# Last expert's tail: the weight loads, the read-back of the accumulated rows, and the order of bias, split and sum steps around the "rest" block

A Trainium2 kernel in Tile, reviewed for correctness before it was run.

## The reference

~~~python
import math
import jax, jax.numpy as jnp
from jax import lax
import numpy as np
D_MODEL = 1024
BATCH = 1
SEQ = 512
DEPTH = 1
D_A = D_MODEL
CONV_A_WIDTH = 3
N_POOL_GROUPS = 4
POOL_GROUP_DIM = D_MODEL // N_POOL_GROUPS
POOL_WINDOWS = (2, 4, 8, 16)
D_C = D_MODEL
CONV_C_WIDTH = 31
N_BRANCHES = 3
IN_SPLITS = (D_A, D_A, D_A, D_MODEL, D_C, D_C, N_BRANCHES * D_MODEL)
D_IN = sum(IN_SPLITS)
N_EXPERTS = 32
TOP_K = 4
D_FF = D_MODEL
SWIGLU_LIMIT = 7.0
SWIGLU_ALPHA = 1.702
EXPERT_BLOCK = 128
LN_EPS = 1e-5
DEEPNORM_ALPHA = (2.0 * DEPTH) ** 0.25
DEEPNORM_BETA = (8.0 * DEPTH) ** -0.25
kernel_name = "hybrid_gated_conv_pool_conformer_moe_deepnorm"
def layer_norm(x, g, b):
    xf = x.astype(jnp.float32)
    mu = jnp.mean(xf, axis=-1, keepdims=True)
    var = jnp.mean(jnp.square(xf - mu), axis=-1, keepdims=True)
    y = (xf - mu) * lax.rsqrt(var + LN_EPS) * g.astype(jnp.float32) + b.astype(jnp.float32)
    return y.astype(x.dtype)
def causal_dwconv(u, w):
    k, c = w.shape
    return lax.conv_general_dilated(
        u, w[:, None, :].astype(u.dtype), window_strides=(1,), padding=[(k - 1, 0)],
        dimension_numbers=("NWC", "WIO", "NWC"), feature_group_count=c)
def causal_multiscale_pool(p):
    bsz, s, _ = p.shape
    pg = p.reshape(bsz, s, N_POOL_GROUPS, POOL_GROUP_DIM).astype(jnp.float32)
    csp = jnp.pad(jnp.cumsum(pg, axis=1), ((0, 0), (1, 0), (0, 0), (0, 0)))
    t = jnp.arange(s)
    outs = []
    for g, w in enumerate(POOL_WINDOWS):
        c = csp[:, :, g]
        upper = c[:, 1:]
        lower = jnp.pad(c, ((0, 0), (w - 1, 0), (0, 0)))[:, :s]
        cnt = jnp.minimum(t + 1, w).astype(jnp.float32)[None, :, None]
        outs.append((upper - lower) / cnt)
    pooled = jnp.stack(outs, axis=2)
    return pooled - pg
def token_mixer(x, w_in, b_in, conv_a, w_out_a, w_pool, scale_pool,
                conv_c, conv_c_b, ln_c_g, ln_c_b, w_out_c, b_out_c, w_o):
    bsz, s, d = x.shape
    z = jnp.einsum("bsd,de->bse", x, w_in) + b_in
    idx = np.cumsum(IN_SPLITS)[:-1].tolist()
    gb_a, gc_a, h_a, p_in, glu_a, glu_b, gate_logits = jnp.split(z, idx, axis=-1)
    u_a = causal_dwconv(gc_a * h_a, conv_a)
    y_a = jnp.einsum("bsc,cd->bsd", gb_a * u_a, w_out_a)
    pooled = causal_multiscale_pool(p_in).astype(x.dtype)
    y_b = jnp.einsum("bsgc,gce->bsge", pooled, w_pool).reshape(bsz, s, d) * scale_pool
    v = glu_a * jax.nn.sigmoid(glu_b)
    v = causal_dwconv(v, conv_c) + conv_c_b
    v = jax.nn.silu(layer_norm(v, ln_c_g, ln_c_b))
    y_c = jnp.einsum("bsc,cd->bsd", v, w_out_c) + b_out_c
    g = jax.nn.sigmoid(gate_logits).reshape(bsz, s, N_BRANCHES, d)
    merged = g[:, :, 0] * y_a + g[:, :, 1] * y_b + g[:, :, 2] * y_c
    return jnp.einsum("bsd,de->bse", merged, w_o)
def moe_ffn(x2, w_router, b_router, w_gu, b_gu, w_down, b_down):
    t_tok, d = x2.shape
    logits = jnp.einsum("td,de->te", x2, w_router).astype(jnp.float32) + b_router.astype(jnp.float32)
    top_vals, top_idx = lax.top_k(logits, TOP_K)
    gates = jax.nn.softmax(top_vals, axis=-1)
    n_assign = t_tok * TOP_K
    flat_e = top_idx.reshape(n_assign)
    order = jnp.argsort(flat_e)
    sorted_e = flat_e[order]
    sorted_tok = (order // TOP_K).astype(jnp.int32)
    sorted_gate = gates.reshape(n_assign)[order]
    counts = jnp.bincount(flat_e, length=N_EXPERTS)
    blocks_per_e = (counts + EXPERT_BLOCK - 1) // EXPERT_BLOCK
    blk_end = jnp.cumsum(blocks_per_e)
    blk_start = blk_end - blocks_per_e
    grp_start = jnp.cumsum(counts) - counts
    rank = jnp.arange(n_assign) - grp_start[sorted_e]
    dest = blk_start[sorted_e] * EXPERT_BLOCK + rank
    n_blocks = -(-n_assign // EXPERT_BLOCK) + N_EXPERTS
    n_slots = n_blocks * EXPERT_BLOCK
    slot_tok = jnp.full((n_slots,), t_tok, jnp.int32).at[dest].set(sorted_tok)
    slot_gate = jnp.zeros((n_slots,), jnp.float32).at[dest].set(sorted_gate)
    block_e = jnp.minimum(jnp.searchsorted(blk_end, jnp.arange(n_blocks), side="right"),
                          N_EXPERTS - 1).astype(jnp.int32)
    x_pad = jnp.concatenate([x2, jnp.zeros((1, d), x2.dtype)], axis=0)
    def expert_block(args):
        tok, e = args
        xb = x_pad[tok]
        h = xb @ w_gu[e] + b_gu[e]
        gate = jnp.minimum(h[:, 0::2], SWIGLU_LIMIT)
        up = jnp.clip(h[:, 1::2], -SWIGLU_LIMIT, SWIGLU_LIMIT)
        act = (up + 1.0) * (gate * jax.nn.sigmoid(SWIGLU_ALPHA * gate))
        return act @ w_down[e] + b_down[e]
    y_blocks = lax.map(expert_block, (slot_tok.reshape(n_blocks, EXPERT_BLOCK), block_e))
    y = y_blocks.reshape(n_slots, d).astype(jnp.float32) * slot_gate[:, None]
    out = jax.ops.segment_sum(y, slot_tok, num_segments=t_tok + 1)[:t_tok]
    return out.astype(x2.dtype)
def setup_inputs(seed: int = 0) -> dict:
    key = jax.random.key(seed)
    ks = jax.random.split(key, 24)
    f32 = jnp.float32
    nrm = lambda k, shape, scale: jax.random.normal(k, shape, f32) * scale
    L = DEPTH
    return {
        "x": jax.random.normal(ks[0], (BATCH, SEQ, D_MODEL), f32),
        "w_in": nrm(ks[1], (L, D_MODEL, D_IN), D_MODEL ** -0.5),
        "b_in": nrm(ks[2], (L, D_IN), 0.02),
        "conv_a": nrm(ks[3], (L, CONV_A_WIDTH, D_A), CONV_A_WIDTH ** -0.5),
        "w_out_a": nrm(ks[4], (L, D_A, D_MODEL), D_A ** -0.5),
        "w_pool": nrm(ks[5], (L, N_POOL_GROUPS, POOL_GROUP_DIM, POOL_GROUP_DIM), POOL_GROUP_DIM ** -0.5),
        "scale_pool": 1.0 + nrm(ks[6], (L, D_MODEL), 0.1),
        "conv_c": nrm(ks[7], (L, CONV_C_WIDTH, D_C), CONV_C_WIDTH ** -0.5),
        "conv_c_b": nrm(ks[8], (L, D_C), 0.02),
        "ln_c_g": 1.0 + nrm(ks[9], (L, D_C), 0.05),
        "ln_c_b": nrm(ks[10], (L, D_C), 0.02),
        "w_out_c": nrm(ks[11], (L, D_C, D_MODEL), D_C ** -0.5),
        "b_out_c": nrm(ks[12], (L, D_MODEL), 0.02),
        "w_o": nrm(ks[13], (L, D_MODEL, D_MODEL), D_MODEL ** -0.5 * DEEPNORM_BETA),
        "ln1_g": 1.0 + nrm(ks[14], (L, D_MODEL), 0.05),
        "ln1_b": nrm(ks[15], (L, D_MODEL), 0.02),
        "w_router": nrm(ks[16], (L, D_MODEL, N_EXPERTS), D_MODEL ** -0.5),
        "b_router": nrm(ks[17], (L, N_EXPERTS), 0.01),
        "w_gu": nrm(ks[18], (L, N_EXPERTS, D_MODEL, 2 * D_FF), D_MODEL ** -0.5),
        "b_gu": nrm(ks[19], (L, N_EXPERTS, 2 * D_FF), 0.02),
        "w_down": nrm(ks[20], (L, N_EXPERTS, D_FF, D_MODEL), D_FF ** -0.5 * DEEPNORM_BETA),
        "b_down": nrm(ks[21], (L, N_EXPERTS, D_MODEL), 0.02),
        "ln2_g": 1.0 + nrm(ks[22], (L, D_MODEL), 0.05),
        "ln2_b": nrm(ks[23], (L, D_MODEL), 0.02),
    }
def reference(x, w_in, b_in, conv_a, w_out_a, w_pool, scale_pool, conv_c, conv_c_b,
              ln_c_g, ln_c_b, w_out_c, b_out_c, w_o, ln1_g, ln1_b, w_router, b_router,
              w_gu, b_gu, w_down, b_down, ln2_g, ln2_b):
    bsz, s, d = x.shape
    for l in range(DEPTH):
        h = token_mixer(x, w_in[l], b_in[l], conv_a[l], w_out_a[l], w_pool[l], scale_pool[l],
                        conv_c[l], conv_c_b[l], ln_c_g[l], ln_c_b[l], w_out_c[l], b_out_c[l], w_o[l])
        x = layer_norm(DEEPNORM_ALPHA * x + h, ln1_g[l], ln1_b[l])
        m = moe_ffn(x.reshape(bsz * s, d), w_router[l], b_router[l], w_gu[l], b_gu[l],
                    w_down[l], b_down[l]).reshape(bsz, s, d)
        x = layer_norm(DEEPNORM_ALPHA * x + m, ln2_g[l], ln2_b[l])
    return x
_drawn_inputs = setup_inputs
def setup_inputs(seed=0):
    import zlib
    import numpy as np
    out = dict(_drawn_inputs(seed))
    spreads = {}
    factors = {'b_in': 3.296,
     'conv_c_b': 3.571,
     'ln_c_g': 3.163,
     'ln_c_b': 7.553,
     'b_out_c': 4.187,
     'b_router': 3.761,
     'b_gu': 8.0,
     'b_down': 6.435,
     'ln2_b': 2.913}
    for name, (base, spread) in spreads.items():
        noise = np.random.default_rng([zlib.crc32(name.encode()), seed]).standard_normal(out[name].shape)
        drawn = base * np.exp(spread * noise) if base else spread * noise
        out[name] = __import__('jax').numpy.asarray(drawn.astype(out[name].dtype))
    for name, factor in factors.items():
        out[name] = (out[name] * factor).astype(out[name].dtype)
    return out
~~~

## The kernel before

This version passed the check below.

Parts that the change does not touch are left out, as marked.

~~~python
import math
from collections import deque
from contextlib import ExitStack
import concourse.bass as bass
import concourse.tile as tile
from concourse import mybir
from concourse._compat import with_exitstack
F32 = mybir.dt.float32
F32R = mybir.dt.float32r
BF = mybir.dt.bfloat16
I32 = mybir.dt.int32
U32 = mybir.dt.uint32
AF = mybir.ActivationFunctionType
OP = mybir.AluOpType
AX = mybir.AxisListType
PSUM = bass.MemoryType.PSUM
ENG = mybir.EngineType
D = 1024
T = 512
KT = D // 128
NT = T // 128
E = 32
TOPK = 4
ALPHA = 2.0 ** 0.25
EPS = 1e-5
LIMIT = 7.0
SWA = 1.702
@with_exitstack
def hybrid_kernel(ctx, tc, x, w_in, b_in, conv_a, w_out_a, w_pool, scale_pool, conv_c, conv_c_b,
                  ln_c_g, ln_c_b, w_out_c, b_out_c, w_o, ln1_g, ln1_b, w_router, b_router,
                  w_gu, b_gu, w_down, b_down, ln2_g, ln2_b, out, dbg=None):
    nc = tc.nc
    dbg = dbg or {}
# ... lines 34 to 37 left out
    consts = ctx.enter_context(tc.tile_pool(name="consts", bufs=1))
    wA = ctx.enter_context(tc.tile_pool(name="wA", bufs=4))
    mixB_cm = tc.tile_pool(name="mixB", bufs=1, side="right")
    mixA_cm = tc.tile_pool(name="mixA", bufs=1, side="right")
    split_cm = tc.tile_pool(name="split", bufs=3, side="right")
    ps_cm = tc.tile_pool(name="psm", bufs=1, space=PSUM)
# ... lines 44 to 48 left out
    ident = consts.tile([128, 128], F32, name="ident")
    jp = mixA.tile([128, 128], F32, name="jp")
    nc.gpsimd.iota(jp, pattern=[[1, 128]], base=0, channel_multiplier=-1,
                   allow_small_or_imprecise_dtypes=True)
    nc.vector.tensor_scalar(ident, jp, 0.0, None, op0=OP.is_equal)
    warm = mixA.tile([128, 1], F32, name="warm")
# ... lines 55 to 57 left out
    for t in range(NT):
        xt_ = split.tile([128, D], F32, name="xk", tag="wh" if t % 2 else "wl")
        nc.sync.dma_start(xt_, x2[t * 128:(t + 1) * 128, :])
        xk.append(xt_)
    def cols(w, c0, n=256):
        return w.rearrange("(k p) e -> p k e", p=128)[:, :, c0:c0 + n]
    SEC = {n: i * D for i, n in enumerate(("gb", "gc", "h", "p", "ga", "glb", "g0", "g1", "g2"))}
# ... lines 65 to 89 left out
    def load_next():
        if njob[0] < len(jobs):
            key, src = jobs[njob[0]]
            njob[0] += 1
            if key[0] == "bg":
                t_ = wA.tile([96, 2 * D], F32, name="bgraw", tag="w")
                for q in range(3):
                    nc.sync.dma_start(t_[32 * q:32 * q + 32, :], b_gu[0])
            else:
                t_ = wA.tile([128, 8, 256], F32, name="w", tag="w")
                if njob[0] == 1:
                    nc.sync.dma_start(t_[:, 0:4, 0:128], src[:, 0:4, 0:128])
                    nc.sync.dma_start(t_[:, 4:8, 0:128], src[:, 4:8, 0:128])
                else:
                    nc.sync.dma_start(t_, src)
            chunks[key] = t_
    load_next()
    praw = mixA.tile([128, 4, 128], F32, name="praw")
    nc.vector.memset(praw, 0.0)
    ca_rows = conv_a[0].rearrange("k (c p) -> (k c) p", p=128)
    cc_rows = conv_c[0].rearrange("k (c p) -> (k c) p", p=128)
    nc.sync.dma_start(praw[0:72, 0, :], b_in[0].rearrange("(c p) -> c p", p=128))
    r0 = 72
    pcol = {"b_in": 0}
    for nm, v in (("conv_c_b", conv_c_b), ("ln_c_g", ln_c_g), ("ln_c_b", ln_c_b),
                  ("b_out_c", b_out_c), ("scale_pool", scale_pool)):
        nc.sync.dma_start(praw[r0:r0 + 8, 0, :], v[0].rearrange("(c p) -> c p", p=128))
        pcol[nm] = r0
        r0 += 8
    nc.sync.dma_start(praw[:, 1, :], cc_rows[0:128, :])
    nc.sync.dma_start(praw[0:120, 2, :], cc_rows[128:248, :])
    nc.sync.dma_start(praw[0:24, 3, :], ca_rows)
    pcol["conv_c"] = 128
    pcol["conv_a"] = 384
    nc.sync.dma_start(chunks["glb", 0][:, :, 128:256], jobs[0][1][:, :, 128:256])
    for _ in range(3):
        load_next()
    wp = psm.tile([128, 4, 128], F32, name="acc", tag="acc", bufs=5)
    for j in range(NWARM):
        nc.tensor.transpose(wp[:, j % 4, :], ident, ident)
    prm = mixA.tile([128, 512], F32, name="prm")
    XHt = mixA.tile([128, KT, T], F32R, name="xh")
    XLt = mixA.tile([128, KT, T], F32R, name="xl")
    XH = [XHt[:, k, :] for k in range(KT)]
    XL = [XLt[:, k, :] for k in range(KT)]
    for t in range(NT):
        ts = slice(t * 128, (t + 1) * 128)
        for kk in range(0, KT, 4):
            p_ = psm.tile([128, 4, 128], F32, name="acc", tag="acc", bufs=5)
# ... lines 139 to 147 left out
    onesm = mixA.tile([128, 128], F32, name="onesm")
    nc.vector.memset(onesm, 1.0 / D)
    rcnt = mixA.tile([128, 4, 16], F32, name="rcnt")
    tcol = mixA.tile([128, 16], F32, name="tcol")
    nc.gpsimd.iota(tcol, pattern=[[1, 16]], base=1, channel_multiplier=0,
                   allow_small_or_imprecise_dtypes=True)
    for g in range(4):
        nc.vector.tensor_scalar(rcnt[:, g, :], tcol, float(2 << g), None, op0=OP.min)
    nc.vector.reciprocal(rcnt, rcnt)
    identb = consts.tile([128, 128], BF, name="identb")
    nc.vector.tensor_copy(identb, ident)
    identr = consts.tile([128, 128], F32R, name="identr")
    nc.vector.tensor_copy(identr, ident)
    def tmp(name):
        return mixA.tile([128, T], F32, name=name, tag="t", bufs=7)
    def slotb(name, dt=F32):
        return mixB.tile([128, T], dt, name=name, tag="b", bufs=20)
    def slotu(name, dt=F32R):
        return mixA.tile([128, T], dt, name=name, tag="u", bufs=16)
# ... lines 167 to 170 left out
    CC, UAH, UAL, M = {}, {}, {}, {}
    PLH, PLL = {}, {}
    SH, SL = {}, {}
    MH, ML = {}, {}
# ... lines 175 to 186 left out
    def post_ga(c, ps):
        v = mixA.tile([128, 30 + T], F32, name="v", tag="v", bufs=5)
# ... lines 189 to 198 left out
        def addsum():
            if c == 0:
                st["sum"] = mixA.tile([128, T], F32, name="csum", tag="csum")
# ... lines 202 to 219 left out
    def ln_tasks():
        def mean():
            pm = psm.tile([128, T], F32, name="stat", tag="stat", bufs=1)
            nc.tensor.matmul(pm, onesm, st["sum"], start=True, stop=True)
            st["pm"] = pm
        bg.append((None, 2))
        bg.append((0.0, mean))
        bg.append((None, 1))
        def center(c):
            def f():
# ... lines 230 to 232 left out
                if c == 0:
                    st["sq"] = mixA.tile([128, T], F32, name="csq", tag="csum")
# ... lines 235 to 240 left out
        def var():
            pv = psm.tile([128, T], F32, name="stat", tag="stat", bufs=1)
            nc.tensor.matmul(pv, onesm, st["sq"], start=True, stop=True)
            st["pv"] = pv
        bg.append((None, 3))
        bg.append((0.0, var))
        bg.append((None, 1))
        def rstd():
            a = tmp("va")
            nc.vector.tensor_scalar(a, st["pv"], EPS, None, op0=OP.add)
            y = mixA.tile([128, T], F32, name="rstd")
# ... lines 252 to 283 left out
    def post_h(c, ps):
        u = mixA.tile([128, 2 + T], F32, name="u", tag="ut", bufs=2)
# ... lines 286 to 309 left out
    def post_p(c, ps):
        g = c // 2
        w = 2 << g
        pt = mixA.tile([128, 16 + T], F32, name="pt", tag="pt", bufs=2)
        nc.gpsimd.memset(pt[:, 0:16], 0.0)
        nc.scalar.activation(pt[:, 16:], ps, AF.Identity, bias=bin_("p", c))
        def f():
            s = pt
            for l in range(g + 1):
                sh = 1 << l
                lo = 2 * sh - 1
                n = mixA.tile([128, 16 + T], F32, name="pw", tag="pw", bufs=2)
# ... lines 322 to 342 left out
    def wo_split(n, a, pool, tags):
        ch = chunks["wo", n]
        if tags:
            h_, l_ = (pool.tile([128, 4, 256], F32R, name="oh", tag=g) for g in tags)
        else:
            h_, l_ = pool.tile([128, 2, 4, 256], F32R, name="ohl", tag="wb2").rearrange("p a k e -> a p k e")
# ... lines 349 to 371 left out
    def do_split(i):
# ... lines 373 to 387 left out
        h_ = split.tile([128, nk, 128], F32R, name="wh", tag="wh")
        l_ = split.tile([128, nk, 128], F32R, name="wl", tag="wl")
# ... lines 390 to 397 left out
    RHS = {"ya": (UAH, UAL), "yb": (PLH, PLL), "yc": (SH, SL)}
    def do_mm(i):
        kind, c, _ = steps[i]
        h_, l_ = wsp.pop(i)
        ps = psm.tile([128, T], F32, name="acc", tag="acc", bufs=5)
# ... lines 403 to 406 left out
        rh, rl = RHS.get(kind, (XH, XL))
        n = len(ks)
        if i == 0:
            for a, b, m in ((h_, rh, 0), (h_, rl, 1), (l_, rh, 2)):
# ... lines 411 to 413 left out
        for j, k in enumerate(ks):
            nc.tensor.matmul(ps, h_[:, j, :], rh[k], start=j == 0, stop=False)
            nc.tensor.matmul(ps, h_[:, j, :], rl[k], start=False, stop=False)
            nc.tensor.matmul(ps, l_[:, j, :], rh[k], start=False, stop=j == n - 1)
        return ps
    AHEAD = 2
    hold = [0]
    for i in range(min(AHEAD, len(steps))):
        do_split(i)
    for i, (kind, c, post) in enumerate(steps):
        if i + AHEAD < len(steps):
            do_split(i + AHEAD)
        else:
            wo_split(0, i + AHEAD - len(steps), split, ("wh", "wl"))
        if kind == "p" and c == 0:
            bg.append((None, 1))
# ... lines 430 to 452 left out
        if i == 0:
            pp = psm.tile([128, 512], F32, name="acc", tag="acc", bufs=5)
# ... lines 455 to 478 left out
    rt = ctx.enter_context(tc.tile_pool(name="rt", bufs=1, reuse_waits="tile"))
    wT = ctx.enter_context(tc.tile_pool(name="wT", bufs=4, reuse_waits="tile"))
    wB1, wB2 = (ctx.enter_context(tc.tile_pool(name=n, bufs=4, reuse_waits="tile")) for n in ("wB1", "wB2"))
    tok_cm = tc.tile_pool(name="tok", bufs=1, reuse_waits="tile")
    tok = tok_cm.__enter__()
    psf_cm = tc.tile_pool(name="psf", bufs=1, space=PSUM, reuse_waits="tile")
    psf = psf_cm.__enter__()
    ln = tok
    R01, R23, gb1, misc = [wT.tile([128, 2, D], F32, name="tk", tag="wt") for _ in range(4)]
    zrow = gb1[:, 0, :]
    misc = misc.rearrange("p a d -> p (a d)")
    jp = ln.tile([128, 128], F32, name="jp2")
    onesm = ln.tile([128, 128], F32, name="onesd")
    wr, wc = (misc[:, 256 * i:256 * i + 256].rearrange("p (k e) -> p k e", k=KT) for i in range(2))
    lraw = ln.tile([16, 128], F32, name="lraw")
    R = [(R01, R23)[t // 2][:, t % 2, :] for t in range(NT)]
    nc.sync.dma_start(lraw[0:8, :], ln1_g[0].rearrange("(c p) -> c p", p=128))
    nc.sync.dma_start(lraw[8:16, :], ln1_b[0].rearrange("(c p) -> c p", p=128))
    nc.sync.dma_start(wr, w_router[0].rearrange("(k p) e -> p k e", p=128))
    brb = ln.tile([128, E], F32, name="brb")
    nc.sync.dma_start(brb, row_bcast(b_router[0], E))
    for t in range(NT):
        nc.sync.dma_start(R[t], x2[t * 128:(t + 1) * 128, :])
    wjobs = []
    for e in range(E):
        for k in range(KT):
            wjobs.append((("gu", e, k), w_gu[0, e, k * 128:(k + 1) * 128, :]))
        for j in range(4):
            wjobs.append((("dn", e, j), w_down[0, e, j * 256:(j + 1) * 256, :].rearrange("(k p) d -> p k d", p=128)))
    W = {}
    wn = [0]
    wpools = [(wB1, "wb1")] * 4 + [(wA, "w")] * 3 + [(wB2, "wb2")] * 2 + [(wA, "w")] + [(wB2, "wb2")] * 2
    RING = 12 + NB3 + 4
    lds, held = [], []
    def wload(n):
        for _ in range(n):
            if wn[0] >= len(wjobs):
                return
            key, src = wjobs[wn[0]]
            pool, tag = wpools[wn[0] % RING]
            shp = [128, 2 * D] if key[0] == "gu" else [128, 2, D]
            t_ = pool.tile(shp, F32, name="w", tag=tag)
            def ld(t_=t_, src=src):
                i = nc.sync.dma_start(t_, src).ins
                if len(lds) >= PACE:
                    tc.add_manual_dep(i, lds[-PACE].name, mybir.DependencyInfo(
                        mybir.DependencyClass.Sync, mybir.DependencyReason.DATA), reason="a few loads under way at a time")
                lds.append(i)
            held.append(ld) if wn[0] >= len(wjobs) - HELD else ld()
            W[key] = t_
            wn[0] += 1
    nc.gpsimd.iota(jp, pattern=[[1, 128]], base=0, channel_multiplier=-1, allow_small_or_imprecise_dtypes=True)
    je = ln.tile([96, E], F32, name="je")
    nc.gpsimd.iota(je, pattern=[[1, E]], base=0, channel_multiplier=-1, allow_small_or_imprecise_dtypes=True)
    pi = ln.tile([128, 5], I32, name="pi")
    nc.gpsimd.iota(pi[:, 0:1], pattern=[[0, 1]], base=0, channel_multiplier=1)
    iote = ln.tile([128, E], F32, name="iote")
    nc.gpsimd.iota(iote, pattern=[[1, E]], base=0, channel_multiplier=0, allow_small_or_imprecise_dtypes=True)
    iots = rt.tile([128, 192], F32, name="iots")
    nc.gpsimd.iota(iots, pattern=[[1, 192]], base=1, channel_multiplier=0, allow_small_or_imprecise_dtypes=True)
    jr = misc[0:64, 1024:1280]
    for u in range(2):
        n = 2 << u
        nc.gpsimd.iota(jr[:, 128 * u:128 * u + 128].rearrange("p (a b) -> p a b", a=n), pattern=[[0, n], [1, 128 // n]],
                       base=0, channel_multiplier=-1, allow_small_or_imprecise_dtypes=True)
    nc.gpsimd.memset(onesm, 1.0 / D)
    NTOK = T + 128
    x1d = tc.dram_tile([NTOK, D], F32, name="x1d")
    accd = tc.dram_tile([NTOK, D], F32, name="accd")
    repm = rt.tile([64, 2, 128], BF, name="repm")
    before = ln.tile([128, 128], BF, name="before")
    ones = ln.tile([128, 128], BF, name="ones")
    sel = rt.tile([96, E], BF, name="sel")
    bgp = rt.tile([96, 2 * D], BF, name="bgp")
    aux = rt.tile([128, NT, E, 6], BF, name="aux")
    cst = rt.tile([128, 3, 3], F32, name="cst")
    kk = rt.tile([128, 3], F32, name="kk")
    def consts_a():
# ... lines 557 to 559 left out
        jf = ln.tile([96, 3, E], F32, name="jf")
# ... lines 561 to 564 left out
    def consts_b():
# ... lines 566 to 570 left out
        pf = ln.tile([128, 5], F32, name="pf")
# ... lines 572 to 581 left out
    def bias_parts(step):
        lo = 32 * step
        if step == 0:
            st["bt"] = split.tile([96, 2 * D], BF, name="bt", tag="wh")
# ... lines 586 to 592 left out
    def wo_mm(n, t, mid=None):
        ts = slice(t * 128, (t + 1) * 128)
        ps = psf.tile([128, 256], F32, name="acc", tag="acc", bufs=3)
        for k in range(KT):
            if k == 4 and mid:
                mid()
            h_, l_ = hs[n, k // 4]
            nc.tensor.matmul(ps, MH[k][:, ts], h_[:, k % 4, :], start=k == 0, stop=False)
            nc.tensor.matmul(ps, ML[k][:, ts], h_[:, k % 4, :], start=False, stop=False)
            nc.tensor.matmul(ps, MH[k][:, ts], l_[:, k % 4, :], start=False, stop=k == KT - 1)
        sl = R[t][:, n * 256:(n + 1) * 256]
        nc.vector.scalar_tensor_tensor(sl, sl, ALPHA, ps, op0=OP.mult, op1=OP.add)
        if n == 0:
            bst[t] = ln.tile([128, 4, 6], F32, name="bst", bufs=4)
# ... lines 607 to 609 left out
    posa = rt.tile([128, NT, E], F32, name="posa")
    cnt = rt.tile([1, E], I32, name="cnt")
    cnx = rt.tile([1, E], I32, name="cnx")
    cmx = rt.tile([1, 1], I32, name="cmx")
    offx = rt.tile([128, E], F32, name="offx")
    lnc = ln.tile([128, 16], F32, name="lnc")
    wsum = ln.tile([128, 2, E], F32, name="wsum")
    v8 = ln.tile([128, NT, 8], F32, name="v8")
    oh = misc[:, 512:1024].rearrange("p (t j e) -> p t j e", t=NT, j=TOPK)
    gd = ln.tile([128, NT, E], F32, name="gd")
    def router_prep(step):
        if step == 0:
            lps = psf.tile([128, 16], F32, name="lnp", tag="rtp", bufs=2)
# ... lines 623 to 628 left out
        else:
            mp = psf.tile([128, 2, E], F32, name="wmean", tag="rtp", bufs=2)
            nc.tensor.matmul(mp, onesm, wsum, start=True, stop=True)
            nc.vector.scalar_tensor_tensor(brb, mp[:, 1, :], float(D), brb, op0=OP.mult, op1=OP.add)
            nc.vector.tensor_tensor(wc, wc, mp[:, 0:1, :].to_broadcast([128, KT, E]), op=OP.subtract)
    def rsq_a(mv, pool):
        q = pool.tile([128, 4], F32, name="rsq", bufs=2)
# ... lines 636 to 644 left out
    def ln_a(t):
        mv = ln.tile([128, 2], F32, name="mv", bufs=2)
# ... lines 647 to 667 left out
    def tr_r(t, k0, n=4):
        p_ = psf.tile([128, n, 128], F32, name="rtp", tag="rtp", bufs=2)
# ... lines 670 to 676 left out
    def lg_mm(t, k0, n=4):
        xt_ = RT.pop((t, k0))
        if not LP:
            LP.append(psf.tile([128, NT, 2, E], F32, name="lg", tag="lg", bufs=1))
# ... lines 681 to 683 left out
    def route_a(t):
        rs = Q[t][0][:, 1:2]
        lg = ln.tile([128, E], F32, name="lgs", bufs=2)
        nc.vector.scalar_tensor_tensor(lg, LP[0][:, t, 0, :], rs, brb, op0=OP.mult, op1=OP.add)
        nc.vector.scalar_tensor_tensor(lg, LP[0][:, t, 1, :], rs, lg, op0=OP.mult, op1=OP.add)
        i8 = ln.tile([128, 8], U32, name="i8", bufs=2)
# ... lines 690 to 692 left out
        mb = ln.tile([128, E], BF, name=f"mb{t}")
        nc.vector.tensor_reduce(mb, oh[:, t].rearrange("p j e -> p e j"), axis=AX.X, op=OP.max)
        MK[t] = mb
    def route_b(t):
        pp_ = psf.tile([128, 2, E], F32, name="pos", tag="pos", bufs=1)
        for q in range(t):
            nc.tensor.matmul(pp_[:, 0, :], ones, MK[q], start=q == 0, stop=False)
        nc.tensor.matmul(pp_[:, 0, :], before, MK[t], start=t == 0, stop=True)
        if t == NT - 1:
            for q in range(NT):
# ... lines 703 to 709 left out
    def gates():
        d = ln.tile([128, NT, TOPK], F32, name="gdif")
        nc.vector.tensor_tensor(d, v8[:, :, 0:TOPK], v8[:, :, 0:1].to_broadcast([128, NT, TOPK]), op=OP.subtract)
        ex = ln.tile([128, NT, TOPK], F32, name="gex")
        nc.scalar.activation(ex, d, AF.Exp)
        nc.scalar.activation(wrm, wrm, AF.Sigmoid)
        sm = ln.tile([128, NT], F32, name="gsum")
# ... lines 717 to 722 left out
        gr = ln.tile([128, NT, E], F32, name="gr")
# ... lines 724 to 726 left out
    wrm = ln.tile([128, 1], F32, name="wrm")
# ... lines 728 to 739 left out
    wo_mm(0, 1)
    nc.sync.dma_start(x1d[T:, :], zrow)
    nc.sync.dma_start(accd[T:, :], zrow)
    split_wo(2)
    wo_mm(0, 2, mid=lambda: router_prep(0))
# ... lines 745 to 785 left out
    moe = ctx.enter_context(tc.tile_pool(name="moe", bufs=1, side="right", reuse_waits="tile"))
    wB3 = ctx.enter_context(tc.tile_pool(name="wB3", bufs=NB3, side="right", reuse_waits="tile"))
# ... lines 788 to 798 left out
    XGb = [moe.tile([128, D], F32, name=f"xg{q}") for q in range(2)]
# ... lines 800 to 807 left out
    def prep_s(e):
        S = moe.tile([128, NT, 192], BF, name="S", bufs=2)
# ... lines 810 to 812 left out
    def finish_idx(ix, sums, c, k):
        p, n = sums.shape[0], sums.shape[1:-1]
        m = math.prod(n)
        f = moe.tile([128, m, 3], F32, name=f"ixf{m}", bufs=2)[0:p]
        r = moe.tile([128, m], F32, name=f"ixr{m}", bufs=2)[0:p]
        if len(n) == 1:
            nc.vector.tensor_mul(f, sums, c)
        else:
            nc.vector.tensor_mul(f.rearrange("p (g u) c -> p g u c", u=n[1]), sums, c)
        nc.vector.tensor_reduce(r, f, axis=AX.X, op=OP.add)
        if len(n) == 1:
            nc.vector.tensor_add(ix, r, k)
        else:
# ... lines 826 to 832 left out
    def pool_count(e):
        return nc.values_load(cnt[0:1, e:e + 1], engines=[ENG.Pool], min_val=0, max_val=T)
    def by_rows(e, f, many=True):
        n = pool_count(e)
        def pick(lo, hi):
# ... lines 838 to 845 left out
    IX, GA = slice(0, 3), slice(3, 6)
    def prep_a(e, cs=slice(0, 6)):
        S = SL_[e]
        ip = pse.tile([64, 3, 6], F32, name="ip", tag="tr")
# ... lines 850 to 852 left out
        if e not in EV:
            EV[e] = moe.tile([64, 3, 6], BF, name="ev", bufs=LEAD)
            IXF[e] = moe.tile([64, 1], I32, name="ixw", bufs=LEAD)
            IXH[e] = moe.tile([64, 1], I32, name="ixh", bufs=LEAD + 2)
            IDX[e] = moe.tile([128, 6], I32, name="ix", bufs=LEAD + 2)
            GATE[e] = moe.tile([128, 6], F32, name="ga", bufs=LEAD + 2)
# ... lines 859 to 863 left out
    def more_sums(ev, cs, us=(0, 1)):
        G = ev.shape[1]
        ip = pse.tile([128, G, len(us), 6], F32, name="ipr", tag="tr")
        for g in range(G):
            for i, u in enumerate(us):
                nc.tensor.matmul(ip[:, g, i, cs], repm[:, u, :], ev[:, g, cs], start=True, stop=True)
        return ip
    def prep_b(e, cs=slice(0, 6)):
# ... lines 872 to 891 left out
    def prep_6(e):
        XG6[e] = [moe.tile([128, D // 2], F32, name="xg6", bufs=2) for _ in range(2)]
        by_more(pool_count(e), lambda g, u: gather(XG6[e][g - 1][:, 0:D >> u], x1rows[u], IDX[e][:, 2 * g + u - 1:2 * g + u]))
    def transp4(src, n=4):
        p_ = pse.tile([128, n, 128], F32, name="tr", tag="tr")
# ... lines 897 to 899 left out
    def prep_t(e):
        xg = XGb[e % 2]
        p_ = pse.tile([128, KT, 64], F32, name="trx", tag="tr")
        for k in range(KT):
            nc.tensor.transpose(p_[:, k, :], xg[0:64, k * 128:(k + 1) * 128], ident[0:64, 0:64])
        XT[e] = moe.tile([128, KT, 64], F32, name="xt", bufs=2)
        nc.scalar.activation(XT[e], p_, AF.Copy)
    UNITS = [("gu", k, a) for k in range(4) for a in range(2)]
    UNITS += [("gu", k, 0) for k in range(4, 8)] + [("gu", k, 1) for k in range(4, 8)]
    UNITS += [("dn", k, 0) for k in range(KT)]
    NU = len(UNITS)
    LAST = [("gu", k, a) for k in range(KT) for a in range(2)] + UNITS[16:]
    def act_chunk(a, h):
        g = moe.tile([128, 256], F32, name="ag", bufs=2)
        s = moe.tile([128, 256], F32, name="as", bufs=2)
# ... lines 915 to 920 left out
    class Group:
# ... lines 922 to 928 left out
        def gu_bias(self, hp, b):
            for i in range(self.n):
                c = 512 * (self.n * b + i)
                nc.tensor.matmul(self.part(hp, i), self.sel, bgp[:, c:c + 512], start=True, stop=False)
        def gu_mm(self, hp, b, k, x, start, stop):
            for i in range(self.n):
# ... lines 935 to 941 left out
    class More(Group):
# ... lines 943 to 950 left out
        def gu(self):
# ... lines 952 to 954 left out
            for b in range(4 // self.n):
                hp = pse.tile([128, 512], F32, name="gu6", tag="tr")
                self.gu_bias(hp, b)
                for k in range(KT):
                    i = k // j_
                    self.gu_mm(hp, b, k, xT[:, k % j_, self.m * i:self.m * i + self.m], False, k == KT - 1)
                act_chunk(self.p[:, 0, 256 * b:256 * b + 256], hp)
        def down(self):
            aT = self.blocks(self.p[:, 1, :])
            nc.scalar.activation(aT, self.transp(self.p[:, 0, :]), AF.Copy)
            dp = pse.tile([128, self.w], F32, name="dp6", tag="tr")
# ... lines 966 to 970 left out
    def gu_unit(e, j):
        kind, k, a = (UNITS if e < E - 1 else LAST)[j]
        if k == 0:
            HP[e, a] = pse.tile([128, 512], F32, name="gu", tag="gu", bufs=4)
            MAIN[e].gu_bias(HP[e, a], a)
        MAIN[e].gu_mm(HP[e, a], a, k, XT[e][:, k, :], False, k == KT - 1)
    def act(e, a):
        if a == 0:
            ACT_[e] = moe2.tile([128, 2, 256], F32, name="aa")
        act_chunk(ACT_[e][:, a, :], HP.pop((e, a)))
    def act_t(e, a):
        if a == 0:
            AT[e] = moe2.tile([128, 4, 128], F32, name="at")
        p_ = transp4(lambda j: ACT_[e][:, a, j * 128:(j + 1) * 128], 2)
        nc.scalar.activation(AT[e][:, 2 * a:2 * a + 2, :], p_, AF.Copy)
    def dn_unit(e, j):
        k = UNITS[j][1]
        if k == 0:
            DP[e] = pse.tile([128, 512], F32, name="dn", tag="dn")
        MAIN[e].dn_mm(DP[e], k, AT[e])
    def finish(e):
        y = moe.tile([128, 512], F32, name="y", bufs=2)
# ... lines 993 to 999 left out
    ENGS = [ENG.PE, ENG.Activation, ENG.DVE, ENG.Pool]
    psf_cm.__exit__(None, None, None)
    pse = ctx.enter_context(tc.tile_pool(name="pse", bufs=2, space=PSUM, reuse_waits="tile"))
# ... lines 1003 to 1014 left out
    wrm2 = moe.tile([128, 1], F32, name="wrm2")
# ... lines 1016 to 1020 left out
    MAIN, MORE = {}, {}
    def branch_gu(e, rv):
        xg = XG6.pop(e)
        pa = [moe.tile([128, 2, 512], F32, name="pa6", bufs=2) for _ in range(2)]
        for g in (1, 2):
            for u in (1, 2):
                c = 2 * g + u - 1
                MORE[e, g, u] = More(e, u, IDX[e][:, c:c + 1], GATE[e][:, c:c + 1], xg[g - 1], pa[g - 1])
        by_more(rv, lambda g, u: MORE[e, g, u].gu(), f"gu_{e}")
        hint(f"dn_{e}", rv)
        wload(8)
    def branch_dn(e, rv):
        by_more(rv, lambda g, u: MORE.pop((e, g, u)).down(), f"dn_{e}")
    nring = [len(wjobs)]
    def ring(shape, dt, name):
        pool, tag = wpools[nring[0] % RING]
        nring[0] += 1
        return pool.tile(shape, dt, name=name, tag=tag)
    FT, FS, GW, FP, LT = [], [], [], [[None, None] for _ in range(NT)], {}
    def last_loads():
        GW.extend(ring([128, 2 * D], F32, "gw") for _ in range(3))
        FS.extend(ring([128, 2, D], F32R, "fs") for _ in range(4))
        FT.extend(GW[q].rearrange("p (t d) -> p t d", t=2) for q in range(2))
        load_sum(nc.sync)
        for q in range(3):
            nc.sync.dma_start(GW[2][32 * q:32 * q + 32, 0:D], b_down[0])
        for ld in held:
            ld()
    def load_sum(eng):
        for q in range(2):
            eng.dma_start(FT[q], accd[256 * q:256 * q + 256, :].rearrange("(t p) d -> p t d", p=128))
    def last_gates():
        b3 = ring([128, 2 * D], F32R, "b3")
        LT["b3"] = b3[:, 0:D]
        LT["gt"], LT["so"] = (b3[:, D + 512 * i:D + 512 * i + 512].rearrange("p (t c) -> p t c", t=NT) for i in range(2))
        LT["ys"] = ring([128, 2, 512], F32R, "ys")
        gs = moe.tile([128, NT, E], F32, name="gs", tag="ag", bufs=2)
        hi = moe.tile([128, NT, E], F32R, name="gh", tag="as", bufs=2)
        g3 = GW[2][:, D:D + NT * 96].rearrange("p (t c) -> p t c", t=NT)
        nc.vector.tensor_reduce(gs, aux[:, :, :, 3:6], axis=AX.X, op=OP.add)
        nc.vector.tensor_copy(hi, gs)
        nc.vector.tensor_copy(g3[:, :, 0:32], hi.bitcast(F32))
        nc.vector.tensor_sub(g3[:, :, 32:64], gs, hi.bitcast(F32))
        nc.vector.tensor_copy(g3[:, :, 64:96], gs)
        p_ = pse.tile([128, 4, 128], F32, name="gT", tag="tr")
        for t in range(NT):
            nc.tensor.transpose(p_[0:96, t, :], g3[:, t, :], ident)
        nc.scalar.activation(LT["gt"][0:96], p_[0:96], AF.Copy)
        p_ = pse.tile([128, 4, 128], F32, name="sT", tag="tr")
        for t in range(NT):
            for q in range(2):
                nc.tensor.matmul(p_[64 * q:64 * q + 64, t, :], SL_[E - 1][:, t, 0:64], identb, start=True, stop=True)
        nc.scalar.activation(LT["so"], p_, AF.Copy)
    def last_bias():
        raw, b3 = GW[2][:, 0:D], LT["b3"]
        nc.scalar.activation(b3[0:96, :], raw[0:96, :], AF.Copy)
        nc.gpsimd.tensor_sub(b3[64:96, :], raw[64:96, :], b3[64:96, :].bitcast(F32))
    def split_sum(t, h_eng, l_eng):
        f = FT[t // 2][:, t % 2, :]
        h_, l_ = LT["f", t] = [v[:, t % 2, :] for v in FS[t // 2 * 2:t // 2 * 2 + 2]]
        if h_eng is nc.scalar:
            nc.scalar.activation(h_, f, AF.Copy)
        else:
            h_eng.tensor_copy(h_, f)
        l_eng.tensor_sub(l_, f, h_.bitcast(F32))
    def last_sum(t, q, tag, bufs=2):
        if FP[t][q] is None:
            FP[t][q] = pse.tile([128, 512], F32, name="fp", tag=tag, bufs=bufs)
        p_ = FP[t][q]
        d = slice(512 * q, 512 * q + 512)
        nc.tensor.matmul(p_, LT["gt"][0:96, t, :], LT["b3"][0:96, d], start=True, stop=False)
        for v in LT["f", t]:
            nc.tensor.matmul(p_, identr, v[:, d], start=False, stop=False)
    def split_sums():
        for t in range(NT):
            split_sum(t, nc.scalar, nc.gpsimd if t == LSP else nc.vector)
    def sums(t, again=False):
        for q in range(2):
            if again:
                nc.tensor.matmul(FP[t][q], LT["gt"][0:96, t, :], LT["b3"][0:96, 0:512], start=False, stop=True)
            last_sum(t, q, *(("gu", 4) if t < 2 else ("tr", 2)))
    def last_y(t):
        for y in LT["y"]:
            for q in range(2):
                p = slice(64 * q, 64 * q + 64)
                nc.tensor.matmul(FP[t][q], LT["so"][p, t, :], y[p, :], start=False, stop=y is LT["y"][1])
    def general():
        with tc.For_i(0, E, 1) as ei:
            pc = moe.tile([128, NT], F32, name="pc")
            nc.vector.tensor_tensor(pc, posa[:, :, bass.ds(ei, 1)].rearrange("p t o -> p (t o)"),
                                    offx[:, bass.ds(ei, 1)].to_broadcast([128, NT]), op=OP.add)
            ax = moe.tile([128, NT, 6], BF, name="ax")
            nc.vector.tensor_copy(ax, aux[:, :, bass.ds(ei, 1), :].rearrange("p t o c -> p t (o c)"))
            sc = moe.tile([96, 64], BF, name="sc")
            nc.vector.tensor_copy(sc, sel[:, bass.ds(ei, 1)].to_broadcast([96, 64]))
            cn = moe.tile([1, 1], I32, name="cn")
            nc.vector.tensor_copy(cn, cnx[:, bass.ds(ei, 1)])
            rv = nc.values_load(cn[0:1, 0:1], min_val=0, max_val=T + 128)
            with tc.If(rv > 192):
                dw = [GW[k // 2][:, k % 2 * D:k % 2 * D + D] for k in range(KT)]
                pa = GW[KT][:, 0:D].rearrange("p (a c) -> p a c", a=2)
                xg = GW[KT][:, D:D + 512]
                def rest(u):
                    with tc.If(rv > 64 * u):
                        S = moe.tile([128, NT, 64], BF, name="Sx")
                        for t in range(NT):
                            one_hot(S, 128, 64, pc[:, t:t + 1], t, 64.0 * (u - 2))
                        ip = pse.tile([64, 6], F32, name="ipx", tag="tr")
                        for t in range(NT):
                            nc.tensor.matmul(ip, S[:, t, :], ax[:, t, :], start=t == 0, stop=t == NT - 1)
                        ev = moe.tile([64, 1, 6], BF, name="evx", bufs=2)
                        nc.vector.tensor_copy(ev[:, 0, :], ip)
                        ip = more_sums(ev, slice(0, 6), (0,))
                        ix = moe.tile([128, 1], I32, name="ixx", bufs=2)
                        finish_idx(ix, ip[:, :, 0, 0:3], cst[:, 1:2, :], kk[:, 1:2])
                        ga = moe.tile([128, 1], F32, name="gax", bufs=2)
                        nc.vector.tensor_reduce(ga, ip[:, :, 0, 3:6], axis=AX.X, op=OP.add)
                        gather(xg, x1rows[1], ix[:, 0:1])
                        m = More(None, 1, ix[:, 0:1], ga[:, 0:1], xg, pa, gw=lambda k: GW[k], dw=lambda k: dw[k], bias=sc)
                        for k in range(KT):
                            nc.scalar.dma_start(GW[k], w_gu[0, bass.ds(ei, 1), k * 128:(k + 1) * 128, :]
                                              .rearrange("o p d -> p (o d)"))
                        m.gu()
# ... lines 1144 to 1155 left out
    for e in range(E):
# ... lines 1157 to 1159 left out
        for j in range(NU):
# ... lines 1161 to 1174 left out
            if e == 0:
                if j == 0:
# ... lines 1177 to 1179 left out
                    moe2 = ctx.enter_context(tc.tile_pool(name="moe2", bufs=1, reuse_waits="tile"))
# ... lines 1181 to 1191 left out
            if j == 15:
                if last:
                    GW.extend(ring([128, 2 * D], F32, "gw") for _ in range(KT + 1 - len(GW)))
                    act_t(e, 0)
                    act(e, 1)
                else:
                    branch_gu(e, rv)
                    act_t(e, 0)
                    act(e, 1)
                    if e + 1 < E - 1:
                        prep_6(e + 1)
                    prep_t(e + 1)
                    if e + 2 < E:
                        prep_a(e + 2)
                    if e + 3 < E:
                        prep_s(e + 3)
            if j == TQ and not last:
                act_t(e, 1)
            if j == PB and e + 2 < E:
                prep_b(e + 2)
            if last:
                if j == 8:
                    last_gates()
                if j == BJ:
                    last_bias()
                    split_sums()
                if j == SJ:
                    sums(0)
                if j == 17:
                    act_t(e, 1)
                    with tc.If(cmax > 192, label="rest"):
                        general()
                        load_sum(nc.scalar)
                        split_sums()
                        sums(0, again=True)
                    nc.scalar.activation(wrm2, wrm2, AF.Sqrt)
                    sums(1)
                if j == 19:
                    sums(2)
                if j == 21:
                    last_sum(3, 0, "dn", 2)
        prev = e, rv
        if e == E - 2:
            load_ln2()
            cmax = nc.values_load(cmx[0:1, 0:1], min_val=0, max_val=T + 128)
    e = E - 1
    yh, yl = LT["ys"][:, 0, :], LT["ys"][:, 1, :]
    ga = GATE[e][:, 0:1]
    nc.scalar.activation(yh, DP[e], AF.Copy, scale=ga)
    nc.vector.scalar_tensor_tensor(yl, DP[e], ga, yh.bitcast(F32), op0=OP.mult, op1=OP.subtract)
    LT["y"] = yh, yl
    for t in range(NT):
        if t == NT - 1:
            last_sum(t, 1, "dn", 2)
        last_y(t)
    F = [FT[t // 2][:, t % 2, :] for t in range(NT)]
    bs = rt.tile([128, NT, 2, 6], F32, name="bs2")
    mv = rt.tile([128, NT, 2], F32, name="mv2")
    qs = rt.tile([128, 5, NT], F32, name="rsq2")
    def stats2(t):
        for q in range(2):
            nc.vector.bn_stats(bs[:, t, q, :], FP[t][q])
        nc.vector.bn_aggr(mv[:, t, :], bs[:, t])
    def rsq2_a(g):
# ... lines 1256 to 1264 left out
    def out_a(t):
        p = F[t][:, 0:PS2[t]]
        nc.scalar.activation(p, FP[t][0][:, 0:PS2[t]], AF.Identity, scale=qs[:, 3, t:t + 1], bias=qs[:, 4, t:t + 1])
        nc.gpsimd.tensor_mul(p, p, g2b[:, 0:PS2[t]])
        nc.gpsimd.tensor_add(p, p, b2b[:, 0:PS2[t]])
    def out_d(t):
        for q, a in ((0, PS2[t]), (1, 0)):
            d = slice(512 * q + a, 512 * q + 512)
            if a < 512:
                nc.vector.scalar_tensor_tensor(F[t][:, d], FP[t][q][:, a:], mv[:, t, 0:1], g2b[:, d],
                                               op0=OP.subtract, op1=OP.mult)
        f = F[t][:, PS2[t]:]
        nc.vector.scalar_tensor_tensor(f, f, qs[:, 3, t:t + 1], b2b[:, PS2[t]:], op0=OP.mult, op1=OP.add)
    def store(t, d):
        nc.sync.dma_start(out2[t * 128:(t + 1) * 128, d], F[t][:, d])
    g0, g1 = slice(0, 2), slice(2, 4)
    stats2(0)
# ... lines 1282 to 1284 left out
    rsq2_b(g0)
    out_a(0)
    out_a(1)
    stats2(3)
    rsq2_a(g1)
    out_d(0)
    rsq2_b(g1)
    out_a(2)
    out_a(3)
    out_d(1)
    out_d(2)
    out_d(3)
    for t in range(NT):
        if PS2[t] < D:
            store(t, slice(PS2[t], D))
        store(t, slice(0, PS2[t]))
PSPL = 384
PS2 = (512, 448, 384, 320)
NB3 = 3
LEAD = 3
PACE = 3
HELD = 6
SJ = 15
BJ = 11
BC = 3
TQ = 18
PB = 19
LSP = 3
STEP = 8
NRM = 4.0
POOLK = (("ga", 0), ("yb", 0), ("p", 1))
NWARM = 14
_INS = ["x", "w_in", "b_in", "conv_a", "w_out_a", "w_pool", "scale_pool", "conv_c", "conv_c_b", "ln_c_g", "ln_c_b",
        "w_out_c", "b_out_c", "w_o", "ln1_g", "ln1_b", "w_router", "b_router", "w_gu", "b_gu", "w_down", "b_down",
        "ln2_g", "ln2_b"]
def kernel(**inputs):
    import numpy as _np
    import concourse.bacc as _bacc
    from concourse.bass_utils import run_bass_kernel_spmd as _run
    nc = _bacc.Bacc("TRN2", target_bir_lowering=False, num_devices=1)
    arrays, args = {}, []
    for name in _INS:
        a = _np.ascontiguousarray(inputs[name])
        arrays[f"in_{name}_dram"] = a
        args.append(nc.dram_tensor(f"in_{name}_dram", a.shape, mybir.dt.from_np(a.dtype),
                                   kind="ExternalInput").ap())
    args.append(nc.dram_tensor("out_0_dram", (1, T, D), F32, kind="ExternalOutput").ap())
# ... lines 1332 to 1336 left out
~~~

## The change

The last six weight loads are no longer kept back: `wload` issues every load at once on the sync queue. The read-back of `accd` and the `b_down` rows move to the gpsimd queue, so they need no place among the weight loads. `last_bias` now runs just before the conditional "rest" block and `split_sums` just after it. The sums for each token block then start once, after the block, and the repeat path (`again=True`) goes away.

~~~diff
--- before.py
+++ after.py
@@ -508,9 +508,9 @@
     W = {}
     wn = [0]
     wpools = [(wB1, "wb1")] * 4 + [(wA, "w")] * 3 + [(wB2, "wb2")] * 2 + [(wA, "w")] + [(wB2, "wb2")] * 2
     RING = 12 + NB3 + 4
-    lds, held = [], []
+    lds = []
     def wload(n):
         for _ in range(n):
             if wn[0] >= len(wjobs):
                 return
@@ -523,9 +523,9 @@
                 if len(lds) >= PACE:
                     tc.add_manual_dep(i, lds[-PACE].name, mybir.DependencyInfo(
                         mybir.DependencyClass.Sync, mybir.DependencyReason.DATA), reason="a few loads under way at a time")
                 lds.append(i)
-            held.append(ld) if wn[0] >= len(wjobs) - HELD else ld()
+            ld()
             W[key] = t_
             wn[0] += 1
     nc.gpsimd.iota(jp, pattern=[[1, 128]], base=0, channel_multiplier=-1, allow_small_or_imprecise_dtypes=True)
     je = ln.tile([96, E], F32, name="je")
@@ -1040,13 +1040,11 @@
     def last_loads():
         GW.extend(ring([128, 2 * D], F32, "gw") for _ in range(3))
         FS.extend(ring([128, 2, D], F32R, "fs") for _ in range(4))
         FT.extend(GW[q].rearrange("p (t d) -> p t d", t=2) for q in range(2))
-        load_sum(nc.sync)
         for q in range(3):
-            nc.sync.dma_start(GW[2][32 * q:32 * q + 32, 0:D], b_down[0])
-        for ld in held:
-            ld()
+            nc.gpsimd.dma_start(GW[2][32 * q:32 * q + 32, 0:D], b_down[0])
+        load_sum(nc.gpsimd)
     def load_sum(eng):
         for q in range(2):
             eng.dma_start(FT[q], accd[256 * q:256 * q + 256, :].rearrange("(t p) d -> p t d", p=128))
     def last_gates():
@@ -1093,12 +1091,10 @@
             nc.tensor.matmul(p_, identr, v[:, d], start=False, stop=False)
     def split_sums():
         for t in range(NT):
             split_sum(t, nc.scalar, nc.gpsimd if t == LSP else nc.vector)
-    def sums(t, again=False):
+    def sums(t):
         for q in range(2):
-            if again:
-                nc.tensor.matmul(FP[t][q], LT["gt"][0:96, t, :], LT["b3"][0:96, 0:512], start=False, stop=True)
             last_sum(t, q, *(("gu", 4) if t < 2 else ("tr", 2)))
     def last_y(t):
         for y in LT["y"]:
             for q in range(2):
@@ -1211,23 +1207,21 @@
                 prep_b(e + 2)
             if last:
                 if j == 8:
                     last_gates()
-                if j == BJ:
-                    last_bias()
-                    split_sums()
-                if j == SJ:
-                    sums(0)
                 if j == 17:
                     act_t(e, 1)
+                    last_bias()
                     with tc.If(cmax > 192, label="rest"):
                         general()
                         load_sum(nc.scalar)
-                        split_sums()
-                        sums(0, again=True)
+                    split_sums()
                     nc.scalar.activation(wrm2, wrm2, AF.Sqrt)
+                if j == 18:
+                    sums(0)
+                if j == 19:
                     sums(1)
-                if j == 19:
+                if j == 20:
                     sums(2)
                 if j == 21:
                     last_sum(3, 0, "dn", 2)
         prev = e, rv
@@ -1302,11 +1296,8 @@
 PS2 = (512, 448, 384, 320)
 NB3 = 3
 LEAD = 3
 PACE = 3
-HELD = 6
-SJ = 15
-BJ = 11
 BC = 3
 TQ = 18
 PB = 19
 LSP = 3
~~~

## The check

The check is the build for the chip, then a run in the instruction-level simulator with its race detector on. The run must end, and the outputs must be finite and agree with the reference within bounds. The ways it can end:

A. it passes
B. a data race: two accesses to the same memory (SBUF, PSUM or DRAM) that nothing orders, a PSUM bank conflict among them
C. a semaphore race: a wait that different increments can meet, or an increment or clear that is not ordered with a wait and can change what the wait sees
D. deadlock or hang: instructions wait on each other for ever, whether the build finds the cycle, the simulator stops, or the run times out
E. NaN or inf turns up in an output or on the way
F. wrong values: finite, but they differ from the reference by more than the check allows
G. a read of memory that was never written or still holds another tile's data, or an access out of bounds
H. the build refuses the kernel: no space, an operand or instruction that the hardware rules do not allow, or a check of the builder such as low-precision accumulation
I. the chip stops the program with an error

## The review, before the run

**Read-back into FT (least trusted).** `load_sum(nc.gpsimd)` writes `FT[0]` and `FT[1]`, which are views of `GW[0]` and `GW[1]`.
- Inside `tc.If(cmax > 192)`, `general()` overwrites both as weights, and `load_sum(nc.scalar)` then fills them again.
- Previously `split_sums` at j = 11 consumed the first load before the If. Now nothing reads it until after the If.
- If the If is skipped, ScalarE, VectorE and Pool must still wait for the gpsimd load, although the last writer in program order is the conditional one. If it is taken, the scalar DMA into `GW[0]` must wait for the gpsimd DMA.
- Both edges lie on tracked tiles. Expert 30's scatters to `accd` appear to follow the same pattern, with a main one outside and `branch_dn` ones inside an If, and that version passed. The edge should hold, but no visible line proves it.

**accd.** It is a `tc.dram_tile`, so the read after the scatters gets a semaphore wait. The shared gpsimd queue would not be enough: the Trainium skill, "DMA: Bandwidth & Descriptors", says a queue does not order a read after an earlier write. The call site of `last_loads` is unchanged, and expert 31's main block goes in through `LT["y"]`, not `accd`.

**Ring slots.** `RING` is 12+3+4 = 19 and there are 384 jobs.
- `GW[0..2]` are ring 384..386, positions 4, 5, 6, all wA. They follow jobs 365..367, expert 30's gu rows 5..7.
- First writes on wA now run `GW[2]`, `GW[0]`, `GW[1]`, `FS[2]`. Four slots serve four tiles, all freed by expert 30, so the order does not matter.
- On wB2, b3 is still written first (j = 8), then `FS[0]`, `FS[1]`, `FS[3]`. The four freed slots are jobs 368, 369, 371 and 372. Job 372 is expert 31's gu row 0, finished at j = 1 in `LAST` order.
- `GW[3..8]` are ring 393..398, positions 13..18, outside wA and wB2.

**Undeferred loads.** Jobs 378..383 reuse the slots of jobs 359..364, which belong to expert 29's last down rows and expert 30's gu rows 0..4. Their readers do not depend on these loads. The `PACE` edge points three loads back, so it cannot form a cycle.

**Pool queue.** The new DMAs wait for expert 30's weight readers and scatters. Nothing they wait for depends on a later Pool instruction.

**GW[2].** The b_down rows land in `[0:96, 0:D]`, and g3 uses columns from D upwards. `last_bias` reads only rows 0..95, before `general()` can overwrite the tile. b3's first D columns are written at j = 17 and first read at j = 18.

**PSUM.** Tags gu 4, tr 2 and dn 2 make 8 banks.
- `FP[0]` takes expert 30's gu slots. `FP[1]` takes expert 31's, free after `act(e, 1)` at j = 15.
- `FP[2]` takes both tr banks at j = 20, after `act_t(e, 1)` and the If. No visible code asks for tr later.
- `FP[3][0]` takes DP[30]'s slot. `FP[3][1]` waits until `yh` and `yl` have read DP[31].
- DP[31] stays open across the If, as before, in its own bank. The Trainium skill, "PSUM — Partial Sum Buffer", limits a first matmul's clearing to its own bank.

**Accumulation.** Each FP starts once with `start=True` in `last_sum` and closes in `last_y`. The dummy closing matmul was needed only for the second start, which is gone.

**Names and steps.** The visible uses of `HELD`, `SJ`, `BJ` and `again` are all removed with their definitions. Steps 18..21 lie inside `range(NU)`, with NU = 24.

**Dtypes and numerics.** The moved DMAs are fp32 to fp32. The split, bias and sum arithmetic is unchanged.

Chances: A 0.87, B 0.04, C 0.01, D 0.03, E 0.01, F 0.01, G 0.01, H 0.02, I 0.00.

Forecast: A.

## The result

The version passed the check. It also gave the right result on a Trainium2 chip.

## Which parts matter

Each of these was run through the same check:

- the change without its part at lines 512 to 512 (from `lds, held = [], []`) of the kernel before: passed the check
- the change without its part at lines 1097 to 1100 (from `def sums(t, again=False):`) of the kernel before: passed the check

## Why

The change passed the check and gave the right result on the chip. What keeps it right is read from the code.

**One path through the sums.** `load_sum(nc.gpsimd)` fills `FT[0]` and `FT[1]`, which are views of `GW[0]` and `GW[1]`. In program order, `general()` may then load weights over them inside `tc.If(cmax > 192, label="rest")`, and `load_sum(nc.scalar)` fills them again from `accd` before the block ends. `split_sums()` now stands after the block. It therefore reads the first load if the block is skipped and the second if it is taken, and the waits must cover both writers. The race detector reported nothing, so the path that ran was ordered.

Leaving `split_sums()` at j = 11 while dropping the repeat would have been a slip. A taken block would then have left the split parts without the extra rows of `general()`, giving finite wrong values. Putting `sums(0)` before `split_sums()` would have failed while the kernel was being built, because `LT["f", t]` would not exist yet. Neither was run.

**Bias before the block.** `last_bias()` reads `b_down` from `GW[2][:, 0:D]`, and `general()` can load `w_gu` rows into `GW[0]` to `GW[7]`. The call stands just before the `If`, so it reads `b_down`. After the block it would read weights once `general()` had loaded them (not run).

**Accumulation.** `last_sum` opens each bank with `start=True`, and `last_y` closes it with the second `y`. The extra closing product under `again` served only to end a group before a second start. With one start per bank it is not needed.

**Slots.** There are 384 jobs and `RING` is 19, so `GW[0..2]` take ring numbers 384 to 386, positions 4 to 6, all in `wA`. `FS[2]` takes 389, position 9, the fourth `wA` entry. First writes on that tag now come in the order `GW[2]`, `GW[0]`, `GW[1]`, `FS[2]`. Four tiles meet four slots, whose earlier holders are jobs 365, 366, 367 and 370, all expert 30's. The changed order cannot leave one of them without a slot.

**Loads no longer held.** Jobs 378 to 383 now load when `wload` reaches them. Their slots last held jobs 359 to 364, taking the left-out ring entries to be evenly shared pools. The `PACE` edge points only to an earlier load, so it adds no cycle. The read-back has left the sync queue and no longer needs a place among these loads.

**PSUM.** Tags `gu`, `tr` and `dn` have 4, 2 and 2 slots, which makes 8 banks. `FP[2]` takes both `tr` slots at j = 20, after `act_t(e, 1)` and after the block. Taking both before the block would leave none for the block's own `tr` tiles while `FP[2]` waits for `last_y` (not run).

**The runs with a part left out.** Restoring `lds, held = [], []` leaves an unused list. Restoring `def sums(t, again=False):` with its extra product leaves a parameter that no call sets. Both passed, as dead code should. They show nothing about the moved steps.

**Not settled.** Nothing shows whether `cmax` exceeded 192, so it is not known which of the two paths through the block was tested. The call site of `last_loads` and the rest of the ring list are in left-out lines.

## On a chip

The result states that the chip gave the right values, so for the inputs of that run the chip bears the simulator out. What remains is any path through `tc.If(cmax > 192, label="rest")` that was not taken, and this rests on the code. The cost of the move to the gpsimd queue is also open: the Trainium skill, "SBUF — State Buffer", says such loads can stall for descriptors while VectorE holds the shared port, which costs time.

## The review in hindsight

The forecast was right. The deciding step was to name the read-back into `FT` as the riskiest place: it has two writers, one conditional, and all its readers now stand after the block. The review traced both paths and left a small chance for B, since no visible line proves the edge.

Counting the ring positions closed the other real worry, the new first-write order on `wA`. The PSUM count of 4, 2 and 2 closed the third.

One flaw is real but small. "Nothing they wait for depends on a later Pool instruction" is stated without a line, though moving the DMAs to the Pool queue makes it a deadlock question. It could have been argued from the read of `accd`. That read must follow expert 30's scatters to be correct, so a right call site already stands after that expert's Pool work.

The review also did not ask whether these inputs take the block at all, which limits how much a pass can show.

## What to carry to other kernels

When steps move across a conditional block, list every buffer the block overwrites. For each one, check that earlier contents are consumed before the block or refilled inside it, and that later readers are right on both paths. When DMAs change queue or order, recount the order of first writes for each tag against its slots. Check too that ordering rests on completion waits: as the review noted, sharing a queue does not order a read after an earlier write.
